# A change to a kernel

A Trainium2 kernel in raw Bass. Each change is traced through the code before it is run; then its result is given, and at the end why.

## The inputs

From the reference program:

~~~python
D_MODEL = 1024
BATCH = 1
SEQ = 256
DEPTH = 2
D_SSM = D_MODEL // 2
SSM_GROUP = 16
SSM_GROUPS = D_SSM // SSM_GROUP
SSM_STATE = 64
DT_MIN = 1e-3
DT_MAX = 1e-1
D_ATTN = D_MODEL - D_SSM
HEAD_DIM = 64
N_HEADS = D_ATTN // HEAD_DIM
MOBA_BLOCK = 256
MOBA_TOPK = 3
Q_CHUNK = 32
REL_BUCKETS = 32
REL_MAX_DIST = 128
CONV_WIDTH = 31
D_CONV = D_MODEL
FFN_HIDDEN = 2816
FFN_CONV_WIDTH = 3
N_EVEN = (DEPTH + 1) // 2
N_ODD = DEPTH // 2
EPS = 1e-6
_first_inputs = first_inputs
_narrow_inputs = first_inputs
GRID_W = 64
CTX_LEN = 256
N_MIXERS = 2
N_MLA = (DEPTH + 1) // 2
N_HYENA = DEPTH // 2
MLA_HEADS = 16
QK_NOPE = 64
QK_ROPE = 32
QK_DIM = QK_NOPE + QK_ROPE
V_HEAD = 64
Q_LORA = 512
KV_LORA = 256
ROPE_THETA = 10000.0
Q_BLOCK = 128
HY_BANDS = 16
HY_POS_DIM = 1 + 2 * HY_BANDS
HY_FILTER_HIDDEN = 64
HY_DECAY_SLOW = math.log(100.0) / 1.5
HY_DECAY_FAST = math.log(100.0) / 0.3
HY_FILTER_INIT = 0.02
D_FF = 2816
F32 = jnp.float32
_drawn_inputs = setup_inputs
def setup_inputs(seed=0):
    out = dict(first_inputs(seed))
    for name, value in second_inputs(seed + 1).items():
        if name != "x":
            out[name + "_2"] = value
    return out
def setup_inputs(seed=0):
    import zlib
    import numpy as np
    out = dict(_drawn_inputs(seed))
    spreads = {}
    factors = {'ctx_2': 8.0,
     'c_ctx_2': 8.0,
     'mod_b_2': 8.0,
     'norm_mix_g_2': 8.0,
     'norm_ffn_g_2': 22.964,
     'mla_w_dq_2': 8.0,
     'mla_g_q_2': 8.0,
     'mla_w_uq_2': 8.0,
     'mla_w_dkv_2': 6.514,
     'mla_g_kv_2': 8.0,
     'mla_w_uk_2': 8.0,
     'mla_w_uv_2': 6.418,
     'mla_w_o_2': 6.906,
     'hy_b_in_2': 8.0,
     'hy_conv_b_2': 8.0,
     'hy_f_b1_2': 4.041,
     'hy_f_freq1_2': 8.0,
     'hy_f_b2_2': 3.249,
     'hy_f_freq2_2': 8.0,
     'hy_decay_2': 4.539,
     'hy_b_out_2': 64.0,
     'ffn_conv_b_2': 61.019}
    for name, (base, spread) in spreads.items():
        noise = np.random.default_rng([zlib.crc32(name.encode()), seed]).standard_normal(out[name].shape)
        drawn = base * np.exp(spread * noise) if base else spread * noise
        out[name] = jnp.asarray(drawn.astype(out[name].dtype))
    for name, factor in factors.items():
        out[name] = (out[name] * factor).astype(out[name].dtype)
    return out
~~~

## The kernel

This version passes the check below. Parts that the changes do not touch are left out, as marked.

~~~python
import math
from contextlib import ExitStack
import numpy as np
import concourse.bass as bass
from concourse import mybir
F32 = mybir.dt.float32
F32R = mybir.dt.float32r
BF16 = mybir.dt.bfloat16
ALU = mybir.AluOpType
ACT = mybir.ActivationFunctionType
AX_X = mybir.AxisListType.X
P = 128
T = 256
D = 1024
DT = D // P
F = 2816
FT = F // P
EPS = 1e-6
CHUNK = 2048
SLOTS = 3
SSM_G, SSM_H, SSM_P = 32, 16, 64
ST = SSM_G * SSM_P // P
UT = SSM_G * SSM_H // P
HEADS, HD = 8, 64
TAPS = 31
PE_TAPS = 8
MH = 16
NOPE, ROPE, VH = 64, 32, 64
QL, KVL = 512, 256
KEYS = 2 * T
HY_HID = 64
MASKED = -1.0e30
# ... lines 33 to 39 left out
COL, _n = {}, 0
for _name, _rows in PAR:
    COL[_name] = _n
    _n += _rows
PAR_ROWS = _n
MOD_COLS = 384
# ... lines 46 to 52 stand in the diff
    t = np.arange(T)
    ident = np.eye(P, dtype=np.float32)
    half = ROPE // 2
# ... lines 56 to 89 left out
def tiled(w):
    return w.reshape(-1, P, w.shape[-1]).transpose(1, 0, 2)
# ... lines 92 to 98 left out
def weight_chunks(w):
# ... lines 100 to 105 left out
    for name, n in STREAM:
# ... lines 107 to 111 left out
        for c in range(n):
# ... lines 113 to 124 left out
            else:
                key = {"ab_in": "ab_w_in", "ab_out": "ab_w_out", "cm_out": "cm_w_out", "dq": "mla_w_dq_2", "mla_out": "mla_w_o_2",
                       "hy_out": "hy_w_out_2"}[name]
                yield columns_of(w[key][0], c, 256)
# ... lines 129 to 135 stand in the diff
    steps = np.repeat(w["ssm_log_dt"].reshape(ST, 2, 1), SSM_P, 2).reshape(ST, P)
    out["par"] = np.concatenate([steps if n == "log_dt" else w[n].reshape(-1, P) for n, _ in PAR]).T
    out["x_t"] = tiled(w["x"][0].T).reshape(P, -1)
# ... lines 139 to 141 left out
    bias = np.where(dist[:, :, None] >= 0, w["rel_bias"][bucket], np.float32(MASKED))
# ... lines 143 to 153 left out
class Count:
    def __init__(self, sem):
        self.sem, self.n = sem, 0
    def on(self, ins):
        ins.then_inc(self.sem, 1)
        self.n += 1
        return self.n
def build(nc, A, out):
    with ExitStack() as ctx:
# ... lines 163 to 165 left out
        def sem(name):
            if name not in names:
                names[name] = ctx.enter_context(nc.semaphore(name))
            return names[name]
        raw = [sb(f"raw{i}", [P, CHUNK]) for i in range(SLOTS)]
# ... lines 171 to 177 left out
        par = sb("par", [P, PAR_ROWS])
        mod = sb("mod", [P, 5, 48])
# ... lines 180 to 183 left out
        ones = sb("ones", [P, P])
        zeros = sb("zeros", [P, 512], BF16)
        eps = sb("eps", [P, 1])
        ARENA = 20992
        arena = sb("arena", [P, ARENA])
        def at(off, *shape):
            n = int(np.prod(shape))
            assert off + n <= ARENA, (off, shape)
            v = arena[:, off:off + n]
            if len(shape) == 2:
                v = v.rearrange("p (a b) -> p a b", a=shape[0])
            if len(shape) == 3:
                v = v.rearrange("p (a b c) -> p a b c", a=shape[0], b=shape[1])
            return v
        HALF = DT // 2 * MOD_COLS
        START_SLOTS = 3
        mod_acc = [at(START_SLOTS * HALF + i * 2 * MOD_COLS, 2, MOD_COLS) for i in range(3)]
        ffn0 = START_SLOTS * HALF + 3 * 2 * MOD_COLS
        gate_c, up_c, gate_s, act_f = (at(ffn0 + 512 * i, 2, T) for i in range(4))
        FREE = ffn0 + 4 * 512
        mod_w = [at((0 if i < START_SLOTS else FREE - START_SLOTS * HALF) + i * HALF, DT // 2, MOD_COLS) for i in range(MOD_SLOTS)]
        e_re, e_im = at(FREE, ST, T), at(FREE + ST * T, ST, T)
        TAIL = FREE + 2 * ST * T
# ... lines 207 to 214 stand in the diff
        back_a, back_b = (at(PREP + 3584 + 512 * i, 2, T) for i in range(2))
# ... lines 216 to 222 stand in the diff
        sig = at(FREE + DT * (T + TAPS - 1), 2, T)
        mean = at(FREE + DT * (T + TAPS - 1) + 512, T)
        diag = [at(ffn0 + i * P, P) for i in range(2 * PE_TAPS)]
        ctx_w = [at(i * DT * CTX_COLS, DT, CTX_COLS) for i in range(3)]
        v_mla = at(0, 2 * KEYS // T, D)
        mla_mod_w = [at(2 * KEYS // T * D + i * HALF, DT // 2, MOD_COLS) for i in range(MLA_MOD_SLOTS)]
        MLA_ACC = 2 * KEYS // T * D + MLA_MOD_SLOTS * HALF
        mla_mod_acc = [at(MLA_ACC + i * 2 * MOD_COLS, 2, MOD_COLS) for i in range(2)]
# ... lines 231 to 254 left out
        cols_ = sb("cols", [P, 23, 16])
# ... lines 256 to 266 left out
        bank = [ctx.enter_context(nc.psum_tensor(f"bank{i}", [P, 512], F32)) for i in range(8)]
        def half(b, e):
            return bank[b][:, e * T:(e + 1) * T]
        stream = []
        Q = {}
        def chunks(name, n):
            Q[name] = sum(k for _, k in stream)
            stream.append((name, n))
# ... lines 275 to 281 stand in the diff
        bank_free = sem("bank_free")
# ... lines 283 to 297 stand in the diff
                        ("hy_out", 4)):
            FILL[name] = _f
# ... lines 300 to 310 left out
        def norm_of(src, g, l=None, sh=0, kt=DT, width=D, parts=(h_hi, h_lo)):
# ... lines 312 to 318 left out
        for e in range(2):
            NORMS.append(norm_of(c_kv[:, :, e, :], column("mla_g_kv_2"), kt=KVL // P, width=KVL,
                                 parts=tuple(kv_part(v)[:, :, e, :] for v in (a_hi, a_lo))))
# ... lines 322 to 325 left out
        SQ, SCALED, H = [0], [0], [0]
# ... lines 327 to 331 left out
        PART = {"attention": [1, 2], "glu": [3, 4], "ssm": [5, 6], "mla_out": [7, 8, 9, 10], "hy_out": [11, 12, 13, 14]}
        HY_WINDOW, HY_TAPS, HY_FILTER, HY_TURN, HY_SPECTRUM = [0, 2], [1, 3], [5, 6], [6, 7, 8, 9], [8, 10]
        def tiles_of(v, p):
# ... lines 335 to 341 stand in the diff
                s = q % SLOTS
                more = 0 if i is None else 6 * i
                if q >= SLOTS:
                    sp.wait_ge(hi_done, q - SLOTS + 1 + more)
                    sp.wait_ge(lo_done, q - SLOTS + 1 + more)
                src = A["stream"][bass.ds(q + more, 1)].rearrange("o p n -> (o p) n")
                sp.dma_start(raw[s][:], src).then_inc(raw_landed[s], 16)
# ... lines 349 to 356 stand in the diff
                if b >= 3:
                    sp.wait_ge(sem("ctx_mod_done"), b - 2)
                sp.dma_start(ctx_w[b % 3], A["ctx_mod"][b].rearrange("p (k n) -> p k n", k=DT)).then_inc(sem(f"ctx_mod_landed{b % 3}"), 16)
            def load_plain(name, c0=0, c1=None):
                for c in range(c0, dict(stream)[name] if c1 is None else c1):
                    load(Q[name] + c)
            def load_ffn(f, b0):
# ... lines 364 to 366 left out
                with sp.Fori(0, 5) as i:
                    for e in range(2):
                        for j in range(3):
                            load(q + 2 + 3 * e + j, i)
                            if b0 is not None:
                                if e == j == 0:
                                    sp.wait_ge(sem("h_ready"), H[FFN_NORM[f] + 1])
                                load_mod(2 * b0 + 3 * e + j, i)
                load(q + 32)
# ... lines 376 to 402 stand in the diff
            load_plain("cm_in", 0, 5)
            sp.wait_ge(sem("mod_turned"), MB[1] + MOD_BLOCKS)
# ... lines 405 to 411 left out
                load_ctx_mod(b)
            load_plain("cm_out", 3)
            load_ffn(1, MB[3])
# ... lines 415 to 421 stand in the diff
            for name in ("uq", "ukv", "mla_out"):
                load_plain(name)
            sp.wait_ge(sem("q_pe_ready"), 1)
# ... lines 425 to 427 left out
            sp.wait_ge(sem("mla_scores"), 2 * MH)
            sp.dma_start(pos, A["hy_z"]).then_inc(sem("hy_net_landed"), 16)
            sp.dma_start(hy_w[0], A["hy_f_w1_2"][0]).then_inc(sem("hy_net_landed"), 16)
# ... lines 431 to 444 left out
            for p in range(4):
                sp.wait_ge(sem("x_ready"), 20 + p + 1)
                sp.dma_start(out[:, 2 * p:2 * p + 2, :], tiles_of(x, p)).then_inc(sem("stored"), 16)
            sp.wait_ge(sem("stored"), 64)
        @block.gpsimd
        def _(pool):
# ... lines 451 to 478 stand in the diff
                    pool.wait_ge(sem("state_ready"), j)
                if j >= 2:
# ... lines 481 to 485 left out
                nc.gpsimd.tensor_tensor(s_[:, 1, :], back_a[:, 1, :], back_b[:, 0, :], ALU.add).then_inc(sem("state_ready"), 1)
            pool.wait_ge(sem("h_ready"), H[8])
# ... lines 488 to 490 left out
        def _(act):
# ... lines 492 to 498 left out
            def hi_upto(q):
                while nxt[0] <= min(q, NQ - 1):
                    hi(nxt[0])
                    nxt[0] += 1
            def square(n, p):
                nc.scalar.activation(tiles_of(sq, p), tiles_of(NORMS[n]["src"], p), ACT.Square).then_inc(sem("sq_ready"), 1)
            def norm_std(n):
                act.wait_ge(sem("norm_sum"), n + 1)
                if n:
                    act.wait_ge(sem("rstd_ready"), n)
                nc.scalar.activation(std[:], bank[7][:, 0:T], ACT.Sqrt, bias=eps[:, 0:1], scale=1.0 / NORMS[n]["width"])\
                    .then_inc(sem("std_ready"), 1)
            def norm_upper(n):
                v = NORMS[n]
                for p in range(v["kt"] // 2):
                    act.wait_ge(sem("scaled"), SCALED[n] + p + 1)
                    for k in range(2 * p, 2 * p + 2):
                        if v["l"] is None:
                            ins = nc.scalar.activation(v["parts"][0][:, k, :], hf[:, k, :], ACT.Copy)
                        else:
                            ins = nc.scalar.activation(v["parts"][0][:, k, :], hf[:, k, :], ACT.Identity,
                                                       bias=mod[:, v["l"], v["sh"] + k:v["sh"] + k + 1])
                    ins.then_inc(sem("upper_ready"), 1)
# ... lines 522 to 529 left out
            def projection_norm(name, n):
                for c in range(4):
                    if c < 3:
                        hi_upto(Q[name] + c + 3)
                    act.wait_ge(bank_free, FILL[name] + c + 1)
# ... lines 535 to 538 left out
            act.dma_start(par[:], A["par"]).then_inc(sem("par_landed"), 16)
            act.dma_start(x[:], A["x_t"].rearrange("p (k t) -> p k t", k=DT)).then_inc(sem("x_landed"), 16)
            act.dma_start(c_raw, A["ssm_c"].rearrange("p (e j c) -> p e j c", e=2, j=ST)).then_inc(sem("c_landed"), 16)
            act.dma_start(b_turned, A["ssm_b"].rearrange("p (e t s) -> p e t s", e=2, t=UT)).then_inc(sem("b_landed"), 16)
# ... lines 543 to 559 stand in the diff
                src = bank[4 + (FILL["ab_in"] + c) % 2][:].rearrange("p (a b) -> p a b", a=2)
                if c < 6:
                    dst = (u_t, q_t, k_t)[c // 2][:, (c % 2) * 2:(c % 2) * 2 + 2, :]
# ... lines 563 to 574 stand in the diff
                    k = 4 * (h % 2) + qt
                    ins = nc.scalar.activation(s, s, ACT.Exp, bias=small[:, k:k + 1], accum_out=small[:, k + 2:k + 3])
                ins.then_inc(sem("exp_ready"), 1)
                act.wait_ge(sem("probs_turned"), h + 1)
                nc.scalar.activation(pT[h % 2], bank[6][:].rearrange("p (a b) -> p a b", a=2), ACT.Copy).then_inc(sem("probs_t"), 1)
                act.wait_ge(sem("head_done"), h + 1)
                r = 64 * (h % 2)
                nc.scalar.activation(q_t[r:r + 64, h // 2, :], bank[7][r:r + 64, 0:T], ACT.Copy).then_inc(sem("att_out"), 1)
            act.wait_ge(sem("att_out"), HEADS)
# ... lines 584 to 606 left out
            def ffn(f):
                last, two = f == LAST_FFN, f >= 2
# ... lines 609 to 611 left out
                def step(s, q, i=None):
                    more = 0 if i is None else 6 * i
                    steps = done + s
                    act.wait_ge(chunk_done, q + 1 + more)
                    for e in range(2):
                        ins = nc.scalar.activation(gate_c[:, e, :], half(4, e), ACT.Identity,
                                                   scale=par[:, bass.ds(wb[center] + 2 * s + e, 1)],
                                                   bias=par[:, bass.ds(bb + 2 * s + e, 1)])
# ... lines 620 to 845 left out
        def _(dve):
            chain = Count(sem("dve_chain"))
            def link(ins):
                dve.wait_ge(chain.sem, chain.on(ins))
            nxt = [0]
            def lo(q, i=None):
                s = q % SLOTS
                dve.wait_ge(hi_done, q + 1 + (0 if i is None else 6 * i))
                nc.vector.tensor_tensor(w_lo[s][:], raw[s][:], w_hi[s][:].bitcast(F32), ALU.subtract).then_inc(lo_done, 1)
            def lo_upto(q):
                while nxt[0] <= min(q, NQ - 1):
# ... lines 857 to 863 stand in the diff
                ring = sums_of(b)
                acc = ring[b % len(ring)]
                if b >= len(ring):
                    dve.wait_ge(sem("mod_turned"), b - len(ring) + 1 + 3 * per)
                last = [None, None]
                for kt in range(DT):
                    kh, e = kt // 4, kt % 2
                    buf, landed, n, _ = MOD_HALF[2 * b + kh]
                    w = buf[:, kt % 4, :]
                    c = silu_c[:, c0 + kt:c0 + kt + 1]
                    if kt % 4 == 0:
                        dve.wait_ge(landed, n + 16 * per)
                    if kt < 2:
# ... lines 877 to 883 stand in the diff
                    if kt == DT // 2 - 1 or kt == DT - 1 and not merge:
                        ins.then_inc(sem("mod_used"), 1)
                        last[e] = None
                    else:
                        last[e] = chain.on(ins)
                if merge:
                    chain_wait(last[1])
                    nc.vector.tensor_tensor(acc[:, 0, :], acc[:, 0, :], acc[:, 1, :], ALU.add).then_inc(sem("mod_used"), 1)
            more = [0]
            def chain_wait(n):
                dve.wait_ge(chain.sem, n + more[0])
            dt, dec, mag, th, k_, r_ = (cols_[:, i, :] for i in range(6))
            sn, cs = cols_[:, 8, :], cols_[:, 9, :]
# ... lines 897 to 902 left out
            def reduce_angle(dst, src, tmp):
# ... lines 904 to 913 left out
                pi = float(np.float32(3.1415925))
                return nc.vector.tensor_scalar(dst, dst, pi, -pi, ALU.min, ALU.max)
            link(reduce_angle(cols_[:, 6, :], th, k_))
            link(nc.vector.tensor_scalar(r_, cols_[:, 6, :], float(np.pi / 2), None, ALU.add))
# ... lines 918 to 927 stand in the diff
            link(nc.vector.tensor_tensor(n1, li, li, ALU.mult))
            link(nc.vector.tensor_tensor(den, n0, n1, ALU.add))
# ... lines 930 to 943 left out
            link(nc.vector.tensor_tensor(c_tmp[1], c_raw[:, 1], cib, ALU.mult))
            link(nc.vector.tensor_tensor(c_of[0], c_tmp[0], c_tmp[1], ALU.subtract))
# ... lines 946 to 961 stand in the diff
                dve.wait_ge(sem("rstd_ready"), n + 1)
            def norm(n):
                v = NORMS[n]
                if n:
                    dve.wait_ge(sem("h_ready"), H[n])
# ... lines 967 to 975 left out
                        ins = nc.vector.scalar_tensor_tensor(hf[:, k, :], v["src"][:, k, :], gain(k), rstd[:], ALU.mult, ALU.mult)
                    ins.then_inc(sem("scaled"), 1)
                def lower(p):
                    dve.wait_ge(sem("upper_ready"), SCALED[n] + p + 1)
                    for k in range(2 * p, 2 * p + 2):
                        up, low = v["parts"][0][:, k, :].bitcast(F32), v["parts"][1][:, k, :]
# ... lines 982 to 986 left out
                    ins.then_inc(sem("h_ready"), 1)
                scaled(0)
                for p in range(pairs):
                    if p + 1 < pairs:
# ... lines 991 to 1008 stand in the diff
                n0_ = chain.on(nc.vector.tensor_tensor(rot_w[:, 0, :], rot_a[:, 0, :], rot_b[:, 1, :], ALU.add))
                n1_ = chain.on(nc.vector.tensor_tensor(rot_w[:, 1, :], rot_a[:, 1, :], rot_b[:, 0, :], ALU.subtract))
                if j >= 2:
                    dve.wait_ge(sem("state_ready"), j - 1)
                for e, n in enumerate((n0_, n1_)):
                    chain_wait(n)
# ... lines 1015 to 1026 left out
            def head(h):
# ... lines 1028 to 1034 left out
                nc.vector.scalar_tensor_tensor(s, bank[3][:].rearrange("p (a b) -> p a b", a=2), HD ** -0.5,
                                               sq[:, 2 * (h % 4):2 * (h % 4) + 2, :], ALU.mult, ALU.add).then_inc(sem("scores_used"), 1)
                dve.wait_ge(sem("scores_used"), h + 1)
                nc.vector.tensor_reduce(small[:, k:k + 2], s, AX_X, ALU.max, negate=True).then_inc(sem("peak_ready"), 1)
                dve.wait_ge(sem("exp_ready"), h + 1)
                link(nc.vector.reciprocal(small[:, k + 2:k + 4], small[:, k + 2:k + 4]))
# ... lines 1041 to 1052 stand in the diff
            for p, n in enumerate(PART["attention"]):
                part_lower(n, tiles_of(h_lo, 2 + p), tiles_of(q_t, p), tiles_of(h_hi, 2 + p))
            for p, n in enumerate(PART["glu"]):
                part_lower(n, tiles_of(a_lo, p), tiles_of(y_ssm, p), tiles_of(a_hi, p))
            for p in range(2):
                dve.wait_ge(bank_free, FILL["glu"] + p + 1)
                nc.vector.tensor_tensor(tiles_of(u_t, p), tiles_of(u_t, p), tiles_of(y_ssm, p), ALU.mult).then_inc(sem("ssm_out"), 1)
# ... lines 1060 to 1082 left out
            def ffn(f, l, b0, c0):
                last, two = f == LAST_FFN, f >= 2
                q0, wb, wu, _, _ = ffn_columns(f)
                done = f * (FT // 2)
                def taps(dst, b, w, s):
                    n = [None, None]
                    shifts = ((0, 1), (2, -1)) if two else ((1, 1), (0, 2))
                    for k, (tap, d) in enumerate(shifts):
                        for e in range(2):
                            if k:
                                chain_wait(n[e])
                            o, src = (dst[:, e, d:], half(b, e)[:, 0:T - d]) if d > 0 else (dst[:, e, 0:T - 1], half(b, e)[:, 1:T])
# ... lines 1095 to 1234 left out
                nc.vector.tensor_tensor(tiles_of(h_lo, p), tiles_of(hf, p), tiles_of(h_hi, p).bitcast(F32), ALU.subtract).then_inc(sem("h_ready"), 1)
# ... lines 1236 to 1382 left out
        def _(pe):
# ... lines 1384 to 1392 left out
            def norm_sum(n):
                for p in range(NORMS[n]["kt"] // 2):
# ... lines 1395 to 1414 stand in the diff
                    if c:
                        norm_pair(n, c - 1)
# ... lines 1417 to 1428 left out
            def feature_chunk(q, fill, kt, hh, hl, staged=None, order=None):
# ... lines 1430 to 1432 left out
                for n in range(tiles):
                    if n % 2 == 0 and fill + n // 2 >= 2:
                        pe.wait_ge(bank_free, fill + n // 2 - 1)
# ... lines 1436 to 1440 left out
                ins.then_inc(chunk_done, 1)
            def h_of(n):
# ... lines 1443 to 1455 stand in the diff
                pe.wait_ge(bank_free, fill - 1)
                for t in range(2):
                    for k in range(DT):
                        tok = slice(t * P, (t + 1) * P)
# ... lines 1460 to 1473 stand in the diff
                r = 32 * (j % 4)
                if j >= 8 and j % 4 == 0:
# ... lines 1476 to 1487 left out
            def head_out(h):
# ... lines 1489 to 1498 left out
                r = 64 * (h % 2)
                for kt in range(2):
# ... lines 1501 to 1506 stand in the diff
            bu(0)
            bu(1)
            scores(0)
            for h in range(HEADS):
                if h + 1 < HEADS:
# ... lines 1512 to 1520 stand in the diff
                if n:
                    pe.wait_ge(sem("hy_hid"), 1)
# ... lines 1523 to 1525 left out
            def ffn(f, b0):
# ... lines 1527 to 1530 left out
                def up_gate(s, q, i=None, staged=None):
                    more = 0 if i is None else 6 * i
# ... lines 1533 to 1623 left out
            pe.wait_ge(sem("h_ready"), H[8])
# ... lines 1625 to 1649 left out
            pe.wait_ge(sem("h_ready"), H[11])
# ... lines 1651 to 1759 left out
    arrays, A = {}, {}
# ... lines 1761 to 1764 left out
        A[name] = nc.dram_tensor("in_" + name, a.shape, mybir.dt.from_np(a.dtype), kind="ExternalInput").ap()
# ... lines 1766 to 1769 left out
~~~

## The check

Each version is built for the chip and then run in the instruction-level simulator with its race detector on. The run must end, and the outputs must be finite and agree with the reference within bounds. A version can fail by a data race, a semaphore race, a deadlock, NaN or inf, wrong values, a read of memory that it has not written, or a refusal by the build. The simulator fills memory that was never written with NaN and refuses most reads of bytes that still belong to an earlier tile.

## Change 1, to the kernel above

~~~diff
--- before.py
+++ after.py
@@ -46,7 +46,10 @@
 MOD_BLOCKS = 6 * D // MOD_COLS
 MOD_SLOTS = 6
 MLA_MOD_SLOTS = 2
-FIRST_BLOCKS = 3 * D // MOD_COLS
+PM_COLS = 256
+PM_BLOCKS = 6 * D // PM_COLS
+PM_FIRST = 2 * D // PM_COLS
+PM_SLOTS, PM_LATE = 8, 6
 CTX_COLS = 256
 CTX_BLOCKS = 2 * D // CTX_COLS
 def consts():
@@ -129,7 +132,10 @@
 def laid_out(w):
     out = {}
     out["stream"] = np.stack([c.reshape(P, CHUNK) for c in weight_chunks(w)])
-    mods = [w["mod_w"][0], w["mod_w"][1], w["mod_w_2"][0], w["mod_w_2"][1]]
+    mods = [w["mod_w"][1], w["mod_w_2"][0], w["mod_w_2"][1]]
+    m = w["mod_w"][0]
+    out["mod_pe"] = np.stack([tiled(m[512 * kh:512 * kh + 512, PM_COLS * b:PM_COLS * b + PM_COLS]).reshape(P, -1)
+                              for b in range(PM_BLOCKS) for kh in range(2)])
     out["mod_stream"] = np.stack([tiled(m[512 * kh:512 * kh + 512, MOD_COLS * b:MOD_COLS * b + MOD_COLS]).reshape(P, -1)
                                   for m in mods for b in range(MOD_BLOCKS) for kh in range(2)])
     out["ctx_mod"] = np.stack([columns_of(w["mod_w_2"][0], b, CTX_COLS).reshape(P, -1) for b in range(CTX_BLOCKS)])
@@ -207,8 +213,13 @@
         u_t, q_t, k_t = (at(4 * T * i, UT, T) for i in range(3))
         v_tok = at(3 * 4 * T, 2, HEADS * HD)
         PREP = 4 * 4 * T
-        late_mod_w = [at(PREP + i * HALF, DT // 2, MOD_COLS) for i in range(MLA_MOD_SLOTS)]
-        late_mod_acc = [at(PREP + MLA_MOD_SLOTS * HALF + i * 2 * MOD_COLS, 2, MOD_COLS) for i in range(2)]
+        PM = DT // 2 * PM_COLS
+        pm_w = [at((0 if i < 4 else FREE - 4 * PM) + i * PM, DT // 2, PM_COLS) for i in range(PM_SLOTS)]
+        pm_late = [raw[i // 2][:, i % 2 * PM:(i % 2 + 1) * PM].rearrange("p (k n) -> p k n", k=DT // 2) for i in range(PM_LATE)]
+        e1, e2, pow_a, pow_b = (at(PREP + 512 * i, 2, ST, 16) for i in range(4))
+        pows = [at(PREP + 2048 + 2 * ST * i, 2, ST) for i in range(8)]
+        pow_sq = at(PREP + 2048 + 2 * ST * 8, 2, ST)
+        e_part = at(PREP + 2560, 2, 16, 16)
         rot_a, rot_b, rot_w = (at(PREP + 512 * i, 2, T) for i in range(3))
         z_buf = [at(PREP + 1536 + 512 * i, 2, T) for i in range(2)]
         s_buf = [at(PREP + 2560 + 512 * i, 2, T) for i in range(2)]
@@ -216,7 +227,8 @@
         b_turned = at(TAIL, 2, UT, P)
         c_turned = at(TAIL + 1024, 2, UT, P)
         y_ssm = at(TAIL + 2048, UT, T)
-        e_tmp = at(TAIL + 2048, ST * T // 4)
+        pm_acc = [at(PREP + 9 * 512, PM_COLS), at(TAIL + 3072, PM_COLS)]
+        silu_wide = at(TAIL + 3072 + PM_COLS, DT, 32)
         c_raw = hf[:, 0:4, :].rearrange("p (e a) (b c) -> p e (a b) c", e=2, c=32)
         c_tmp = [hf[:, 4 + 2 * i:6 + 2 * i, :].rearrange("p a (b c) -> p (a b) c", c=32) for i in range(2)]
         padded = at(FREE, DT, T + TAPS - 1)
@@ -275,7 +287,7 @@
         for _name, _count in STREAM:
             chunks(_name, _count)
         LAST_FFN = 3
-        MB = {0: 0, 1: MOD_BLOCKS, 3: 2 * MOD_BLOCKS, 4: 3 * MOD_BLOCKS}
+        MB = {1: 0, 3: MOD_BLOCKS, 4: 2 * MOD_BLOCKS}
         NQ = sum(k for _, k in stream)
         raw_landed = [sem(f"raw_landed{i}") for i in range(SLOTS)]
         hi_done, lo_done, chunk_done = sem("hi_done"), sem("lo_done"), sem("chunk_done")
@@ -283,15 +295,27 @@
         mod_landed = [sem(f"mod_landed{i}") for i in range(MOD_SLOTS)]
         mla_mod_landed = [sem(f"mla_mod_landed{i}") for i in range(MLA_MOD_SLOTS)]
         MOD_HALF, _n_ = [], {}
-        for m in range(2 * 4 * MOD_BLOCKS):
+        for m in range(2 * 3 * MOD_BLOCKS):
             j, stage = m % (2 * MOD_BLOCKS), m // (2 * MOD_BLOCKS)
-            late = stage == 0 and j >= 2 * FIRST_BLOCKS
-            n = MLA_MOD_SLOTS if late else (START_SLOTS, MOD_SLOTS, MOD_SLOTS, MLA_MOD_SLOTS)[stage]
-            two = late or stage == 3
-            buf, landed = ((late_mod_w if late else mla_mod_w, mla_mod_landed) if two else (mod_w, mod_landed))
+            two = stage == 2
+            n = MLA_MOD_SLOTS if two else MOD_SLOTS
+            buf, landed = (mla_mod_w, mla_mod_landed) if two else (mod_w, mod_landed)
             key = (two, j % n)
             _n_[key] = _n_.get(key, 0) + 16
             MOD_HALF.append((buf[j % n], landed[j % n], _n_[key], n))
+        pm_landed = [sem(f"pm_landed{i}") for i in range(PM_SLOTS)]
+        PM_PIECE, _n_ = [], [0] * PM_SLOTS
+        for m in range(2 * PM_BLOCKS):
+            k = m % PM_SLOTS if m < 2 * PM_FIRST else (m - 2 * PM_FIRST) % PM_LATE
+            _n_[k] += 16
+            PM_PIECE.append(((pm_w if m < 2 * PM_FIRST else pm_late)[k], pm_landed[k], _n_[k]))
+        def late_blocks(h):
+            return range(PM_FIRST + 3 * max(h - 1, 0), min(PM_FIRST + 3 * h, PM_BLOCKS))
+        def pm_part(b):
+            return half(2 + b % 2, 0) if b < PM_FIRST else half(2, 0)
+        def pm_columns(b):
+            c = 2 * b if b < PM_FIRST else T + 2 * b
+            return bank[6 if b < PM_FIRST else 2][:, c:c + 2]
         FILL, _f = {}, 0
         for name, n in (("ab_in", 8), ("glu", 2), ("ab_out", 4), ("ffn0", 0), ("cm_in", 8), ("cm_out", 4), ("ffn1", 0),
                         ("dq", 2), ("dkv", 3), ("uq", 6), ("ukv", 16), ("mla_out", 4), ("ffn2", 0), ("hy_in", 12), ("hy_y", 4),
@@ -335,7 +359,7 @@
             return v[:, 2 * p:2 * p + 2, :]
         LANDED = [16 * (q // SLOTS + 1) for q in range(NQ)]
         def sums_of(b):
-            return late_mod_acc if FIRST_BLOCKS <= b < MOD_BLOCKS else mla_mod_acc if b >= MB[4] else mod_acc
+            return mla_mod_acc if b >= MB[4] else mod_acc
         @block.sync
         def _(sp):
             def load(q, i=None):
@@ -349,8 +373,7 @@
             def load_mod(m, i=None):
                 more = 0 if i is None else 6 * i
                 buf, landed, _, n = MOD_HALF[m]
-                if m >= n:
-                    sp.wait_ge(sem("mod_used"), m - n + 1 + more)
+                sp.wait_ge(sem("mod_used"), MOD_SLOTS + m - n + 1 + more)
                 src = A["mod_stream"][bass.ds(m + more, 1)].rearrange("o p (k n) -> (o p) k n", k=DT // 2)
                 sp.dma_start(buf, src).then_inc(landed, 16)
             def load_ctx_mod(b):
@@ -376,27 +399,38 @@
                 if b0 is not None:
                     for kh in range(2):
                         load_mod(2 * b0 + 30 + kh)
-            for b in range(FIRST_BLOCKS):
-                for kh in range(2):
-                    load_mod(2 * b + kh)
-            load_plain("ab_in", 0, 3)
-            sp.wait_ge(sem("mod_turned"), FIRST_BLOCKS)
-            for b in range(FIRST_BLOCKS, MOD_BLOCKS):
-                c = b - FIRST_BLOCKS
-                if c < 5:
-                    load_plain("ab_in", c + 3, c + 4)
-                elif c == 5:
-                    load_plain("glu")
-                else:
-                    load_plain("ab_out", c - 6, c - 5)
-                for kh in range(2):
-                    load_mod(2 * b + kh)
-            sp.wait_ge(sem("h_ready"), H[1])
-            for h in range(HEADS):
+            def load_pm(m):
+                buf, landed, _ = PM_PIECE[m]
+                first = 0 if m < 2 * PM_FIRST else 2 * PM_FIRST
+                n = PM_LATE if first else PM_SLOTS
+                if m >= first + n:
+                    sp.wait_ge(sem("pm_used"), m - n + 1)
+                sp.dma_start(buf, A["mod_pe"][m].rearrange("p (k n) -> p k n", k=DT // 2)).then_inc(landed, 16)
+            def load_bias(h):
                 if h >= 4:
                     sp.wait_ge(sem("scores_used"), h - 3)
                 sp.dma_start(sq[:, 2 * (h % 4):2 * (h % 4) + 2, :], A["bias"][h].rearrange("p (t k) -> p t k", t=2))\
                     .then_inc(sem(f"bias_back{h // 4}"), 16)
+            for m in range(2 * PM_FIRST):
+                load_pm(m)
+                if m == 11:
+                    load_plain("ab_in", 0, 1)
+            load_plain("ab_in", 1, 6)
+            sp.wait_ge(sem("h_ready"), H[1])
+            for h in range(4):
+                load_bias(h)
+            load_plain("ab_in", 6)
+            load_plain("glu")
+            load_plain("ab_out", 0, 2)
+            sp.wait_ge(hi_done, Q["ab_out"] + 2)
+            sp.wait_ge(lo_done, Q["ab_out"] + 2)
+            for h in range(1, HEADS):
+                for b in late_blocks(h):
+                    load_pm(2 * b)
+                    load_pm(2 * b + 1)
+                if h <= 4:
+                    load_bias(h + 3)
+            sp.wait_ge(sem("pm_used"), 2 * PM_BLOCKS)
             for c in range(2, 4):
                 load(Q["ab_out"] + c)
             load_ffn(0, MB[1])
@@ -415,7 +449,7 @@
             for name in ("dq", "dkv"):
                 load_plain(name)
                 if name == "dq":
-                    sp.wait_ge(sem("mod_used"), 2 * MB[4])
+                    sp.wait_ge(sem("mod_used"), MOD_SLOTS + 2 * MB[4])
                     sp.dma_start(ctx_t, A["ctx_t"].rearrange("p (k t) -> p k t", k=DT)).then_inc(sem("ctx_landed"), 16)
                     for n, dst in (("rope_cos", rope_cos), ("rope_sin", rope_sin), ("turn", turn_w)):
                         sp.dma_start(dst, A[n]).then_inc(sem("rope_landed"), 16)
@@ -451,28 +485,6 @@
             done = Count(sem("pool_chain"))
             def link(ins):
                 pool.wait_ge(done.sem, done.on(ins))
-            pool.wait_ge(sem("theta_ready"), 1)
-            pr, pi, qr, qi, t0, t1 = (cols_[:, i, :] for i in range(12, 18))
-            m = 1
-            for step in range(8):
-                n = min(m, T // 4)
-                for t in range(0, m, n):
-                    tmp = e_tmp[:, 0:ST * n].rearrange("p (a b) -> p a b", a=ST)
-                    br, bi = (v.unsqueeze(2).broadcast_to([P, ST, n]) for v in (pr, pi))
-                    lo, up = slice(t, t + n), slice(m + t, m + t + n)
-                    nc.gpsimd.tensor_tensor(e_re[:, :, up], e_re[:, :, lo], br, ALU.mult)
-                    link(nc.gpsimd.tensor_tensor(tmp, e_im[:, :, lo], bi, ALU.mult))
-                    link(nc.gpsimd.tensor_tensor(e_re[:, :, up], e_re[:, :, up], tmp, ALU.subtract))
-                    nc.gpsimd.tensor_tensor(e_im[:, :, up], e_re[:, :, lo], bi, ALU.mult)
-                    link(nc.gpsimd.tensor_tensor(tmp, e_im[:, :, lo], br, ALU.mult))
-                    link(nc.gpsimd.tensor_tensor(e_im[:, :, up], e_im[:, :, up], tmp, ALU.add))
-                nc.gpsimd.tensor_tensor(qr, pr, pr, ALU.mult)
-                nc.gpsimd.tensor_tensor(qi, pi, pi, ALU.mult)
-                link(nc.gpsimd.tensor_tensor(t0, pr, pi, ALU.mult))
-                nc.gpsimd.tensor_tensor(pr, qr, qi, ALU.subtract)
-                link(nc.gpsimd.tensor_tensor(pi, t0, t0, ALU.add))
-                m *= 2
-            nc.gpsimd.tensor_copy(t1, t0).then_inc(sem("e_ready"), 1)
             for j in range(ST):
                 pool.wait_ge(sem("scan_done"), j + 1)
                 if j >= 1:
@@ -543,17 +555,28 @@
             act.dma_start(ident[:], A["ident"]).then_inc(sem("ident_landed"), 16)
             act.wait_ge(sem("par_landed"), 16)
             nc.scalar.activation(silu_c[:], par[:, COL["c"]:COL["c"] + 24], ACT.Silu).then_inc(sem("silu_c_ready"), 1)
+            act.wait_ge(sem("const_ready"), 1)
+            nc.scalar.activation(silu_wide[:, :, 0], par[:, COL["c"]:COL["c"] + DT], ACT.Silu).then_inc(sem("wide_ready"), 1)
             nc.scalar.activation(cols_[:, 0, :], par[:, COL["log_dt"]:COL["log_dt"] + ST], ACT.Exp).then_inc(sem("dt_ready"), 1)
             act.wait_ge(sem("decay_ready"), 1)
             nc.scalar.activation(cols_[:, 2, :], cols_[:, 1, :], ACT.Exp).then_inc(sem("mag_ready"), 1)
             act.wait_ge(sem("angle_ready"), 1)
             nc.scalar.activation(cols_[:, 8:10, :], cols_[:, 6:8, :], ACT.Sin).then_inc(sem("sin_ready"), 1)
+            def pm_copy(b):
+                act.wait_ge(sem("pm_used"), 2 * b + 2)
+                if b >= 2:
+                    act.wait_ge(sem("pm_turned"), b - 1)
+                nc.scalar.activation(pm_acc[b % 2], pm_part(b), ACT.Copy).then_inc(sem("pm_copied"), 1)
             act.wait_ge(sem("x_landed"), 16)
-            for p in range(4):
-                square(0, p)
-            norm_std(0)
+            for b in range(PM_FIRST):
+                if b < 4:
+                    square(0, b)
+                if b == 6:
+                    norm_std(0)
+                    hi_upto(0)
+                pm_copy(b)
+            norm_upper(0)
             hi_upto(2)
-            norm_upper(0)
             for c in range(8):
                 q = Q["ab_in"] + c
                 act.wait_ge(chunk_done, q + 1)
@@ -563,12 +586,13 @@
                 else:
                     dst = v_tok[:, :, (c - 6) * 256:(c - 5) * 256]
                 if c == 0:
-                    act.wait_ge(sem("mod_used"), 2 * FIRST_BLOCKS)
-                    act.wait_ge(sem("mod_turned"), FIRST_BLOCKS)
+                    act.wait_ge(sem("pm_used"), 2 * PM_FIRST)
                 nc.scalar.activation(dst, src, ACT.Copy).then_inc(bank_free, 1)
                 hi_upto(q + 3)
             pT = [hf[:, 4 + 2 * i:6 + 2 * i, :] for i in range(2)]
             for h in range(HEADS):
+                for b in late_blocks(h):
+                    pm_copy(b)
                 act.wait_ge(sem("peak_ready"), h + 1)
                 for qt in range(2):
                     s = hf[:, 2 * (h % 2) + qt, :]
@@ -857,7 +881,8 @@
                     lo(nxt[0])
                     nxt[0] += 1
             nc.vector.memset(ones[:], 1.0)
-            nc.vector.memset(eps[:], EPS)
+            nc.vector.memset(eps[:], EPS).then_inc(sem("mod_used"), MOD_SLOTS)
+            nc.vector.memset(silu_wide, 0.0)
             nc.vector.memset(zeros[:], 0.0).then_inc(sem("const_ready"), 1)
             def mod_block(b, c0, i=None, merge=False):
                 per = 0 if i is None else i
@@ -877,7 +902,7 @@
                         ins = nc.vector.tensor_scalar(acc[:, e, :], w, c, None, ALU.mult)
                     else:
                         if last[e] is None:
-                            dve.wait_ge(sem("mod_used"), 2 * b + 1 + 6 * per)
+                            dve.wait_ge(sem("mod_used"), MOD_SLOTS + 2 * b + 1 + 6 * per)
                         else:
                             chain_wait(last[e])
                         ins = nc.vector.scalar_tensor_tensor(acc[:, e, :], w, c, acc[:, e, :], ALU.mult, ALU.add)
@@ -918,10 +943,6 @@
             reduce_angle(cols_[:, 7, :], r_, k_).then_inc(sem("angle_ready"), 1)
             dve.wait_ge(sem("sin_ready"), 1)
             dve.wait_ge(sem("mag_ready"), 1)
-            nc.vector.memset(e_re[:, :, 0:1], 1.0)
-            nc.vector.memset(e_im[:, :, 0:1], 0.0)
-            nc.vector.tensor_copy(cols_[:, 12, :], cs)
-            nc.vector.tensor_copy(cols_[:, 13, :], sn).then_inc(sem("theta_ready"), 1)
             nc.vector.tensor_tensor(abr, mag, cs, ALU.mult)
             link(nc.vector.tensor_tensor(abi, mag, sn, ALU.mult))
             nc.vector.tensor_tensor(n0, lr, lr, ALU.mult)
@@ -946,16 +967,46 @@
             nc.vector.tensor_tensor(c_tmp[0], c_raw[:, 0], cib, ALU.mult)
             link(nc.vector.tensor_tensor(c_tmp[1], c_raw[:, 1], crb, ALU.mult))
             nc.vector.scalar_tensor_tensor(c_of[1], c_tmp[0], -1.0, c_tmp[1], ALU.mult, ALU.subtract).then_inc(sem("c_ready"), 1)
-            dve.wait_ge(sem("silu_c_ready"), 1)
-            for b in range(4):
-                mod_block(b, 0)
+            nc.vector.tensor_copy(pows[0][:, 0, :], cs)
+            link(nc.vector.tensor_copy(pows[0][:, 1, :], sn))
+            for k in range(7):
+                p, p2 = pows[k], pows[k + 1]
+                square = chain.on(nc.vector.tensor_tensor(pow_sq, p, p, ALU.mult))
+                nc.vector.scalar_tensor_tensor(p2[:, 1, :], p[:, 0, :], 2.0, p[:, 1, :], ALU.mult, ALU.mult)
+                chain_wait(square)
+                link(nc.vector.tensor_tensor(p2[:, 0, :], pow_sq[:, 0, :], pow_sq[:, 1, :], ALU.subtract))
+            for e in (e1, e2):
+                nc.vector.memset(e[:, 0, :, 0:1], 1.0)
+                ins = nc.vector.memset(e[:, 1, :, 0:1], 0.0)
+            link(ins)
+            for k in range(4):
+                m = 1 << k
+                for e, p in ((e2, pows[k]), (e1, pows[4 + k])):
+                    lo_, up = e[:, :, :, 0:m], e[:, :, :, m:2 * m]
+                    pr, pi = (p[:, i, :].unsqueeze(1).unsqueeze(3).broadcast_to([P, 2, ST, m]) for i in range(2))
+                    nc.vector.tensor_tensor(pow_a[:, :, :, 0:m], lo_, pr, ALU.mult)
+                    link(nc.vector.tensor_tensor(pow_b[:, :, :, 0:m], lo_, pi, ALU.mult))
+                    nc.vector.tensor_tensor(up[:, 0], pow_a[:, 0, :, 0:m], pow_b[:, 1, :, 0:m], ALU.subtract)
+                    link(nc.vector.tensor_tensor(up[:, 1], pow_a[:, 1, :, 0:m], pow_b[:, 0, :, 0:m], ALU.add))
+            def e_pair(g):
+                j = slice(2 * g, 2 * g + 2)
+                a, b = ([e[:, i, j, :].unsqueeze(k).broadcast_to([P, 2, 16, 16]) for i in range(2)] for e, k in ((e1, 3), (e2, 2)))
+                er, ei = (v[:, j, :].rearrange("p j (a b) -> p j a b", b=16) for v in (e_re, e_im))
+                nc.vector.tensor_tensor(er, a[0], b[0], ALU.mult)
+                link(nc.vector.tensor_tensor(e_part, a[1], b[1], ALU.mult))
+                link(nc.vector.tensor_tensor(er, er, e_part, ALU.subtract))
+                nc.vector.tensor_tensor(ei, a[0], b[1], ALU.mult)
+                link(nc.vector.tensor_tensor(e_part, a[1], b[0], ALU.mult))
+                link(nc.vector.tensor_tensor(ei, ei, e_part, ALU.add))
             def mod_out(l, b, name, row, first=0, last=48):
                 dve.wait_ge(sem("mod_turned"), b)
                 bias = par[:, COL[name] + row + first:COL[name] + row + last]
                 link(nc.vector.tensor_tensor(mod[:, l, first:last], bank[6][:, first:last], bias, ALU.add))
-            for b in range(4, FIRST_BLOCKS):
-                mod_block(b, 0)
-            mod_out(0, FIRST_BLOCKS, "mod_b", 0, 0, 24)
+            def first_mod_out(b0, b1):
+                dve.wait_ge(sem("pm_turned"), b1)
+                bias = par[:, COL["mod_b"] + 2 * b0:COL["mod_b"] + 2 * b1]
+                src = bank[6][:, 0:2 * b1] if b0 == 0 else bank[2][:, T + 2 * b0:T + 2 * b1]
+                link(nc.vector.tensor_tensor(mod[:, 0, 2 * b0:2 * b1], src, bias, ALU.add))
             def norm_rstd(n):
                 dve.wait_ge(sem("std_ready"), n + 1)
                 nc.vector.reciprocal(rstd[:], std[:]).then_inc(sem("rstd_ready"), 1)
@@ -991,18 +1042,17 @@
                         scaled(p + 1)
                     lower(p)
             lo_upto(0)
+            first_mod_out(0, PM_FIRST)
             dve.wait_ge(sem("x_landed"), 16)
             dve.wait_ge(sem("c_ready"), 1)
             norm(0)
             lo_upto(2)
             for c in range(8):
-                mod_block(FIRST_BLOCKS + c, 0, merge=True)
+                e_pair(c)
                 lo_upto(Q["ab_in"] + c + 3)
-            dve.wait_ge(bank_free, FILL["ab_in"] + 8)
-            mod_out(0, MOD_BLOCKS, "mod_b", 0, 24, 48)
             def ssm_tile(j):
                 dve.wait_ge(sem("bu_ready"), j + 1)
-                bu = bank[j % 3][:].rearrange("p (a b) -> p a b", a=2)
+                bu = bank[j % 2][:].rearrange("p (a b) -> p a b", a=2)
                 nc.vector.tensor_tensor(rot_a, bu, e_re[:, j, :].unsqueeze(1).broadcast_to([P, 2, T]), ALU.mult)
                 nc.vector.tensor_tensor(rot_b, bu, e_im[:, j, :].unsqueeze(1).broadcast_to([P, 2, T]), ALU.mult).then_inc(sem("bu_used"), 1)
                 dve.wait_ge(sem("bu_used"), j + 1)
@@ -1041,12 +1091,12 @@
                 for qt in range(2):
                     ins = nc.vector.tensor_scalar(s[:, qt, :], s[:, qt, :], small[:, k + 2 + qt:k + 3 + qt], None, ALU.mult)
                 ins.then_inc(sem("probs_ready"), 1)
-            dve.wait_ge(sem("e_ready"), 1)
             for h in range(HEADS):
                 ssm_tile(2 * h)
                 ssm_tile(2 * h + 1)
                 head(h)
             y_out(UT - 1)
+            first_mod_out(PM_FIRST, PM_BLOCKS)
             def part_lower(n, dst, src, up):
                 dve.wait_ge(sem("part_hi"), n)
                 nc.vector.tensor_tensor(dst, src, up.bitcast(F32), ALU.subtract).then_inc(sem("part_ready"), 1)
@@ -1395,20 +1445,37 @@
                     norm_pair(n, p)
             def mod_turn(b, column, i=None, parts=2):
                 ring = sums_of(b)
-                pe.wait_ge(sem("mod_used"), 2 * b + 2 + (0 if i is None else 6 * i))
+                pe.wait_ge(sem("mod_used"), MOD_SLOTS + 2 * b + 2 + (0 if i is None else 6 * i))
                 for n in range(3):
                     for e in range(parts):
                         ins = nc.tensor.matmul(bank[6][:, bass.ds(column + n, 1)], ring[b % len(ring)][:, e, n * P:(n + 1) * P], ones[:, 0:1],
                                                start=(e == 0), stop=(e == parts - 1))
                 ins.then_inc(sem("mod_turned"), 1)
             pe.wait_ge(sem("const_ready"), 1)
-            for b in range(4):
-                mod_turn(b, 3 * b)
-            pe.wait_ge(sem("ident_landed"), 16)
-            for b in range(4, FIRST_BLOCKS):
-                mod_turn(b, 3 * b)
+            def pm_block(b):
+                if b >= 2:
+                    pe.wait_ge(sem("pm_copied"), b - 1)
+                for kh in range(2):
+                    buf, landed, n = PM_PIECE[2 * b + kh]
+                    pe.wait_ge(landed, n)
+                    for g in range(4):
+                        ins = nc.tensor.matmul(pm_part(b)[32 * g:32 * g + 32, :], silu_wide[:, 4 * kh + g, :], buf[:, g, :],
+                                               start=(kh == 0), stop=(kh == 1))
+                    ins.then_inc(sem("pm_used"), 1)
+            def pm_turn(b):
+                pe.wait_ge(sem("pm_copied"), b + 1)
+                for n in range(2):
+                    ins = nc.tensor.matmul(pm_columns(b)[:, n:n + 1], pm_acc[b % 2][:, n * P:(n + 1) * P], ones[:, 0:1], start=True, stop=True)
+                ins.then_inc(sem("pm_turned"), 1)
+            pe.wait_ge(sem("wide_ready"), 1)
+            for b in range(PM_FIRST):
+                pm_block(b)
+                if b:
+                    pm_turn(b - 1)
                 if b == 4:
                     norm_sum(0)
+            pm_turn(PM_FIRST - 1)
+            pe.wait_ge(sem("ident_landed"), 16)
             def projection(name, n, staged, order=None):
                 for c in range(4):
                     feature_chunk(Q[name] + c, FILL[name] + c, DT, h_hi, h_lo, None if c else staged, order)
@@ -1443,13 +1510,8 @@
                 return sem("h_ready"), [H[n] + p + 1 for p in range(NORMS[n]["kt"] // 2)]
             def part_of(*names):
                 return sem("part_ready"), [v for name in names for v in PART[name]]
-            def late_turn(c):
-                b = FIRST_BLOCKS + c
-                mod_turn(b, 3 * b, parts=1)
             for c in range(6):
                 feature_chunk(Q["ab_in"] + c, FILL["ab_in"] + c, DT, h_hi, h_lo, staged=None if c else h_of(0))
-                if c:
-                    late_turn(c - 1)
             for c in range(6, 8):
                 q, fill = Q["ab_in"] + c, FILL["ab_in"] + c
                 chunk_ready(q)
@@ -1460,14 +1522,12 @@
                         ins = three(half(4 + fill % 2, t), w_at(q, k, DT, 0, 256), (h_hi[:, k, tok], h_lo[:, k, tok]),
                                     k == 0, k == DT - 1, swap=True)
                 ins.then_inc(chunk_done, 1)
-                late_turn(c - 1)
-            late_turn(7)
             def bu(j):
-                if j >= 3:
-                    pe.wait_ge(sem("bu_used"), j - 2)
+                if j >= 2:
+                    pe.wait_ge(sem("bu_used"), j - 1)
                 r = slice(32 * (j % 4), 32 * (j % 4) + 32)
                 for e in range(2):
-                    ins = nc.tensor.matmul(half(j % 3, e), b_turned[r, e, j // 4, :], u_t[r, j // 4, :], start=True, stop=True)
+                    ins = nc.tensor.matmul(half(j % 2, e), b_turned[r, e, j // 4, :], u_t[r, j // 4, :], start=True, stop=True)
                 ins.then_inc(sem("bu_ready"), 1)
             def y_of(j):
                 pe.wait_ge(sem("state_ready"), j + 1)
@@ -1501,6 +1561,11 @@
                     ins = nc.tensor.matmul(bank[7][r:r + 64, 0:T], v_tok[:, kt, h * HD:(h + 1) * HD], hf[:, 4 + 2 * (h % 2) + kt, :],
                                            start=(kt == 0), stop=(kt == 1))
                 ins.then_inc(sem("head_done"), 1)
+            def pm_step(blocks):
+                for b in blocks:
+                    if b > PM_FIRST:
+                        pm_turn(b - 1)
+                    pm_block(b)
             pe.wait_ge(bank_free, FILL["ab_in"] + 8)
             pe.wait_ge(sem("b_landed"), 16)
             pe.wait_ge(sem("c_ready"), 1)
@@ -1512,9 +1577,14 @@
                     bu(2 * h + 2)
                     bu(2 * h + 3)
                     scores(h + 1)
+                late = list(late_blocks(h))
+                pm_step(late[0:1])
                 y_of(2 * h)
+                pm_step(late[1:2])
                 y_of(2 * h + 1)
+                pm_step(late[2:3])
                 head_out(h)
+            pm_turn(PM_BLOCKS - 1)
             feature_chunk(Q["glu"], FILL["glu"], UT, a_hi, a_lo, part_of("glu"))
             projection("ab_out", 1, part_of("attention", "ssm"), [4, 5, 6, 7, 0, 1, 2, 3])
             def filter_layer(n):
~~~

### Trace

1. Hunks in order.
- Constants: PM_COLS 256, PM_BLOCKS 24, PM_FIRST 8, PM_SLOTS 8, PM_LATE 6.
- `laid_out`: layer 0 modulation moves to `mod_pe`, and `mod_stream` keeps three matrices.
- Arena: adds `pm_w`, `pm_late` (halves of `raw`), `e1`, `e2`, `pow_a`, `pow_b`, `pows`, `pow_sq`, `e_part`, `pm_acc`, `silu_wide`; drops `e_tmp`.
- `MB` is renumbered to 0, 16, 32; `MOD_HALF` shrinks; `PM_PIECE`, `late_blocks`, `pm_part`, `pm_columns` are new.
- Sync: `load_mod` waits with an offset of MOD_SLOTS; the load order changes.
- GpSimd: the e table is removed.
- ScalarE: `silu_wide`, `pm_copy`. VectorE: seeds `mod_used` with 6, builds the e table, adds `first_mod_out`.
- PE: `pm_block`, `pm_turn`; `bu` uses banks 0 and 1.

2. Arena, in floats. HALF = 1536, ffn0 = 4608 + 2304 = 6912, FREE = 8960, TAIL = 17152, PREP = 4096, PM = 1024. `pm_w[0..3]` is 0..4096 and `pm_w[4..7]` is 8960..13056. `e1` to `pow_b` fill 4096..6144, `pows` 6144..6400, `pow_sq` to 6432, `e_part` 6656..7168. `pm_acc[0]` is 8704..8960, just past `back_b` (PREP+4608 = 8704). `pm_acc[1]` is 20224..20480 and `silu_wide` 20480..20736, under 20992. `y_ssm` ends at 20224. Everything fits.

3. Could new writers hit `pm_w` while PE reads it? `u_t`, `q_t`, `k_t`, `v_tok` cover 0..4096; ScalarE waits `pm_used` 16 at c == 0. `e_re` covers `pm_w[4..7]`; `e_pair` follows `first_mod_out(0, PM_FIRST)`, which waits `pm_turned` 8, after all sixteen pieces. Closed by those waits.

4. Initial phase. Sync loads pieces 0..7; piece 8 waits `pm_used` 1, piece 11 waits 4, then chunk 0 loads. PE block 0 needs `wide_ready`, which follows `const_ready`; the `silu_wide` memset precedes the memset carrying `const_ready`. Block 2 waits `pm_copied` 1. Copy 2 waits `pm_turned` 1, and turn 0 is issued after block 1. Turn 3 comes after block 4, then `norm_sum(0)`; the four squares precede copies 0..3. `norm_std` at b == 6 therefore proceeds, then `hi_upto(0)` gets its chunk. Block 7 waits copied 6, turn 7 waits copied 8. No cycle.

5. Arithmetic of the block. Each g writes partitions 32g..32g+31, starts the Trainium skill's TensorE page permits. Its PSUM page makes the zero region bank × written quadrants, so interleaving g across kh leaves the other groups' bits alone. Only column 0 of each 32-wide stationary is nonzero; the four partial sums stand on rows 0, 32, 64, 96, and other rows are written zeros. The ones product adds them into column 2b+n. `4 * kh + g` matches the 512-row pieces. Values agree.

6. Bank conflicts. First blocks alternate banks 2 and 3, with block b waiting for copy b-2. Late blocks all use bank 2, columns 0..255. Block 8 waits copied 7, meaning copy 6. For block 9, turn 8 first waits copied 9, meaning copy 8. Turn columns T+16..T+47 are written in bank 2 only after that copy. `bu` no longer uses bank 2 and scores use bank 3, free after turn 7's wait for copied 8. `first_mod_out(8, 24)` waits `pm_turned` 24. The start flag clears bits, not data, so earlier columns survive.

7. `pm_late` in `raw`: Q["glu"] = 8 and, with one glu chunk, Q["ab_out"] = 9. Sync waits `hi_done` and `lo_done` for 11. At c = 7 both engines run up to chunk 10, giving 11 before their head loops. Reloading chunk 11 waits `pm_used` 48. Piece 22 reuses slot 0 after `pm_used` 17, so piece 16 is consumed. Landing counts start at 32 on reused semaphores 0..5 and go to 48 for pieces 16..21, as `_n_` continues.

8. Late blocks: h = 0 none, h = 1 gives 8..10, h = 5 gives 20..22, h = 6 gives 23, h = 7 none. All sixteen are covered. Is there a cycle at h = 1? ScalarE waits for three copies before exp. PE needs `y_of(2)` and `y_of(3)` between them; these need GpSimd, which needs `ssm_tile(2)` and `ssm_tile(3)`, both issued by VectorE before `head(1)`. `bu(4)` waits `bu_used` 3 and `bu(5)` waits 4, from those same tiles. `scores(2)` needs only the early part of `head(1)`. Sync's bias 4 waits `scores_used` 1. At h = 4 `y_of(8)` has a further wait whose producer is left out, so its exact place is not visible.

9. E table. `pows[k]` holds the 2^k power; `e2` takes k 0..3, `e1` takes 4..7. At m = 8 entries 8..15 are filled. `er`, `ei` form a0·b0 − a1·b1 and a0·b1 + a1·b0 with t = 16a + b, from the same `cs`, `sn` as before. Every read of a just-written temporary follows `link` or `chain_wait`. `rot_a` overwrites `e1` on the same engine after links, and GpSimd touches `s_buf` only after `scan_done`.

10. Removed waits. `e_ready` is replaced by VectorE's own order and `scan_done`. The VectorE `bank_free` wait is covered by `bu_ready`, since PE waits for 8 first. `silu_c_ready` is gone from the printed VectorE path, yet VectorE meets later ScalarE completions such as `sin_ready`; that queue is strict FIFO.

11. `mod_used` seed. Piece 0 in trip i waits 6 + 0 − 6 + 1 + 6i = 1 + 6i, meaning 6i − 5 real uses: right for slot reuse. PE waits 6 + 2b + 2, and the MLA point 6 + 64 = 70; consistent. The increment is 6 on an engine instruction. The Trainium skill's overview states compute semaphores by 1, which leaves a build risk; it does not show that a larger value is refused.

12. MB[1] is now 0. In `mod_block`, `if b >= len(ring)` is false for b = 0, 1, 2 on every looped trip, so the `mod_turned` wait disappears there. Can VectorE rewrite `mod_acc[0]` in trip 1 before PE turns trip 0? Reuse is a whole six-chunk trip apart. VectorE's FFN work depends on matmul output and on `hi_done`, but the exact placement of `mod_turn` and `mod_block` is in left-out lines. The printed lines neither prove a race nor fully close it.

13. Weighing. Slots, banks, counts and table algebra agree. The riskiest access is the looped rewrite of `mod_acc`, expected to be ordered through PE's later chunks; second is the increment of 6. No certain fault follows from the printed lines, so a pass is forecast, with a data race as the main alternative.

Verdict before the run: it passes the check (chance of passing: 64 in 100).

### Result

The version passed the check. It also gave the right result on a Trainium2 chip.

## Why change 1 passed

A near version failed with a data race:

~~~text
PsumBankConflict: PSUM bank conflict (core 0): PE WRITE(bank3) and the earlier Activation READ(bank3) both use PSUM bank 3, partitions 0-31, and nothing orders them: the earlier instruction is Activation instruction #12 and engine PE is only synchronized with Activation instructions through #7.
Prior Instruction I-980 : ACT Activation wait:S[pm_used]>=2 out=[dt.float32@arena_set+8704:[[20992, 128], [1, 256]]] in=[dt.float32@bank3_set:[[512, 128], [1, 256]], 0, 1, 0] func=ActivationFunctionType.Copy  update:S[pm_copied]++1
[cut]
~~~

From that version to this one (the hunks that bear on the fault; 7 others are left out):

~~~diff
--- before.py
+++ after.py
@@ -313,8 +313,8 @@
             return range(PM_FIRST + 3 * max(h - 1, 0), min(PM_FIRST + 3 * h, PM_BLOCKS))
         def pm_part(b):
-            return half(3, b % 2) if b < PM_FIRST else half((7, 4)[b % 2], 1)
+            return half(2 + b % 2, 0) if b < PM_FIRST else half(2, 0)
         def pm_columns(b):
             c = 2 * b if b < PM_FIRST else T + 2 * b
-            return bank[6 if b < PM_FIRST else 5][:, c:c + 2]
+            return bank[6 if b < PM_FIRST else 2][:, c:c + 2]
         FILL, _f = {}, 0
         for name, n in (("ab_in", 8), ("glu", 2), ("ab_out", 4), ("ffn0", 0), ("cm_in", 8), ("cm_out", 4), ("ffn1", 0),
@@ -1056,5 +1053,5 @@
             def ssm_tile(j):
                 dve.wait_ge(sem("bu_ready"), j + 1)
-                bu = bank[j % 3][:].rearrange("p (a b) -> p a b", a=2)
+                bu = bank[j % 2][:].rearrange("p (a b) -> p a b", a=2)
                 nc.vector.tensor_tensor(rot_a, bu, e_re[:, j, :].unsqueeze(1).broadcast_to([P, 2, T]), ALU.mult)
                 nc.vector.tensor_tensor(rot_b, bu, e_im[:, j, :].unsqueeze(1).broadcast_to([P, 2, T]), ALU.mult).then_inc(sem("bu_used"), 1)
@@ -1527,9 +1524,9 @@
                 ins.then_inc(chunk_done, 1)
             def bu(j):
-                if j >= 3:
-                    pe.wait_ge(sem("bu_used"), j - 2)
+                if j >= 2:
+                    pe.wait_ge(sem("bu_used"), j - 1)
                 r = slice(32 * (j % 4), 32 * (j % 4) + 32)
                 for e in range(2):
-                    ins = nc.tensor.matmul(half(j % 3, e), b_turned[r, e, j // 4, :], u_t[r, j // 4, :], start=True, stop=True)
+                    ins = nc.tensor.matmul(half(j % 2, e), b_turned[r, e, j // 4, :], u_t[r, j // 4, :], start=True, stop=True)
                 ins.then_inc(sem("bu_ready"), 1)
             def y_of(j):
@@ -1565,4 +1562,9 @@
                                            start=(kt == 0), stop=(kt == 1))
                 ins.then_inc(sem("head_done"), 1)
+            def pm_step(blocks):
+                for b in blocks:
+                    if b > PM_FIRST:
+                        pm_turn(b - 1)
+                    pm_block(b)
             pe.wait_ge(bank_free, FILL["ab_in"] + 8)
             pe.wait_ge(sem("b_landed"), 16)
@@ -1576,13 +1578,12 @@
                     bu(2 * h + 3)
                     scores(h + 1)
-                for b in late_blocks(h):
-                    pm_block(b)
-                    if b > PM_FIRST:
-                        pm_turn(b - 1)
-                if h == HEADS - 1:
-                    pm_turn(PM_BLOCKS - 1)
+                late = list(late_blocks(h))
+                pm_step(late[0:1])
                 y_of(2 * h)
+                pm_step(late[1:2])
                 y_of(2 * h + 1)
+                pm_step(late[2:3])
                 head_out(h)
+            pm_turn(PM_BLOCKS - 1)
             feature_chunk(Q["glu"], FILL["glu"], UT, a_hi, a_lo, part_of("glu"))
             projection("ab_out", 1, part_of("attention", "ssm"), [4, 5, 6, 7, 0, 1, 2, 3])
~~~

The tightest place is PSUM sharing between PE and ScalarE. The rule comes from the Trainium skill's PSUM page, and the message enforces it: two engines may not touch one bank and quadrant unordered, even at different columns.

In the near version `half(3, b % 2)` put all first blocks in bank 3. The message's read waits `pm_used` >= 2 and writes arena 8704, so it is `pm_copy(0)`. The unordered PE write is likely block 1's first column group, on partitions 0-31. `pm_block` waits on `pm_copied` only from b = 2, so separate halves did not help.

Now `half(2 + b % 2, 0)` gives neighbouring blocks different banks. Block b returns to a bank only after `pm_copied` reaches b-1, which is copy b-2. Late blocks share bank 2. There `pm_step` issues `pm_turn(b - 1)`, which waits for `pm_copied` b, before `pm_block(b)`. The near version issued the block first. That order with a single bank would leave the copy of b-1 unordered (not run). `bu` moved to `j % 2`, with its wait tightened to `bu_used` j-1, so bank 2 is free for this.

The trace in hindsight. The forecast was right. Step 6 decided it: it names the alternating banks 2 and 3, the wait for copy b-2, and the turn before each late block. The arena offsets, the `pm_late` reload counts and the 6 + 64 = 70 wait recount correctly.

The result settles step 11's doubt, since the increment of 6 builds and also gave the right result on the chip. Step 12's concern is real in the printed code: `b >= len(ring)` is false for b = 0, 1, 2. The race detector found no fault there, but the lines that order it are left out, so that part rested on a guess. Step 8's extra wait in `y_of(8)` was unseen too.

To carry over. When matmul output is staged in PSUM for another engine to copy out, check by bank and quadrant, not by column half, that the next PE write to that bank waits for the earlier copy. Where blocks share one bank, check that the wait is issued before the next block.
